# A change to a kernel

A Trainium2 kernel in raw Bass. Each change is traced through the code before it is run; then its result is given, and at the end why.

## The inputs

From the reference program:

~~~python
D_MODEL = 1024
BATCH = 1
SEQ = 1024
DEPTH = 1
MIX_WIDTH = 512
N_BRANCH = 4
MLA_HEADS = 8
QK_NOPE = 64
QK_ROPE = 32
V_HEAD = 64
Q_LORA = 384
KV_LORA = 256
ROPE_THETA = 10000.0
Q_BLOCK = 128
POOL_WINDOWS = (2, 4, 8, 16)
POOL_GROUP = MIX_WIDTH // 4
SSD_HEADS = 8
SSD_HEADDIM = 64
SSD_GROUPS = 2
SSD_STATE = 64
SSD_CHUNK = 128
CONV_WIDTH = 4
SSD_XBC = SSD_HEADS * SSD_HEADDIM + 2 * SSD_GROUPS * SSD_STATE
LRU_BLOCKS = 8
LRU_BLOCK = MIX_WIDTH // LRU_BLOCKS
LRU_C = 8.0
D_FF = 4 * D_MODEL
PLE_DIM = 256
EPS = 1e-6
SPLIT_SIZES = (Q_LORA, KV_LORA, QK_ROPE,
               MIX_WIDTH,
               MIX_WIDTH, SSD_XBC, SSD_HEADS,
               MIX_WIDTH, MIX_WIDTH,
               N_BRANCH * D_MODEL)
IN_COLS = sum(SPLIT_SIZES)
GRID_W = 64
CTX_LEN = 256
CHUNK = 64
GLA_HEADS = 4
GLA_DK = 64
GLA_DV = 128
GLA_GATE_RANK = 16
GLA_GATE_TAU = 16.0
RET_HEADS = 4
RET_DK = 128
RET_DV = 128
RET_GAMMA_EXP0 = 5
ROPE_BASE = 10000.0
N_EXPERTS = 16
EXPERT_FF = 1408
def setup_inputs(seed=0):
    out = dict(first_inputs(seed))
    for name, value in second_inputs(seed + 1).items():
        if name != "x":
            out[name + "_2"] = value
    return out
def setup_inputs(seed=0):
    import zlib
    import numpy as np
    out = dict(_drawn_inputs(seed))
    spreads = {}
    factors = {'q_norm': 8.0,
     'kv_norm': 8.0,
     'ssd_conv_b': 7.222,
     'lru_conv_b': 3.253,
     'lru_b_a': 64.0,
     'lru_b_i': 64.0,
     'g_ple': 7.845,
     'norm1_w_2': 4.745,
     'gla_gate_b_2': 5.283,
     'gla_norm_w_2': 8.0,
     'ret_norm_w_2': 8.0,
     'norm2_w_2': 6.914}
    for name, (base, spread) in spreads.items():
        noise = np.random.default_rng([zlib.crc32(name.encode()), seed]).standard_normal(out[name].shape)
        drawn = base * np.exp(spread * noise) if base else spread * noise
        out[name] = jnp.asarray(drawn.astype(out[name].dtype))
    for name, factor in factors.items():
        out[name] = (out[name] * factor).astype(out[name].dtype)
    return out
~~~

## The kernel

This version passes the check below. Parts that the changes do not touch are left out, as marked.

~~~python
from contextlib import ExitStack
import numpy as np
import concourse.bass as bass
from concourse import mybir
F32 = mybir.dt.float32
F32R = mybir.dt.float32r
I32 = mybir.dt.int32
U32 = mybir.dt.uint32
ALU = mybir.AluOpType
AF = mybir.ActivationFunctionType
AX = mybir.AxisListType
EPS = 1e-6
T = 1024
S = 1280
# ... lines 15 to 20 left out
def offsets(table):
    out, at = {}, 0
# ... lines 23 to 31 left out
        self.at, self.holder, self.strict = {}, {}, False
# ... lines 33 to 36 left out
    def bank(self, b, *event):
        was = self.holder.get(b, ("none",))
        self.holder[b] = event
        return self(*was)
# ... lines 41 to 43 left out
    def up(self, *event):
        self.n += self.by
        if event:
            self.count.at[event] = (self.sem, self.n)
        return self.sem, self.by
# ... lines 49 to 55 left out
    def wait_ge(self, sem, value):
        return self
    def then_inc(self, sem, by):
        return self
# ... lines 60 to 67 left out
        self.gen, self.at, self.u = gen, at, 0
    def fill(self, n, *point, least=0):
        for _ in range(n):
# ... lines 71 to 73 left out
        self.at[point] = self.u
# ... lines 75 to 77 left out
        self.at[point] = 10 ** 6
# ... lines 79 to 81 left out
        self.at[point] = self.u
class Follow:
    def __init__(self, gen, at):
        self.gen, self.at, self.u = gen, at, 0
# ... lines 86 to 90 left out
def program(nc, I, out):
    ctx = ExitStack()
    on = Count()
# ... lines 94 to 97 left out
    def dma_sem(name):
        return sem("dma_" + name, 16)
    base = {}
    def sb(name, n, dt=F32, c=ctx, p=128):
        base[name] = nc.sbuf_base
        return c.enter_context(nc.sbuf_tensor(name, [p, n], dt))[:, :]
    def scratch(name, shape):
        return nc.dram_tensor(name, shape, F32, kind="Internal").ap()
    D_u = scratch("D_u", [22, 128, T])
    D_g = scratch("D_g", [32, 128, T])
    D_y = scratch("D_y", [16, 128, T])
    D_dt = scratch("D_dt", [8, T])
    D_xb = scratch("D_xb", [8, 128, T])
    D_v = scratch("D_v", [29, 128, 1280])
    D_o = scratch("D_o", [8, 128, T])
# ... lines 113 to 118 stand in the diff
    warm = sb("warm", 1)
    bank = [ctx.enter_context(nc.psum_tensor(f"bank{i}", [128, 512], F32))[:, :] for i in range(8)]
    def pr(name, i=0, n=1):
        return par[:, PO[name][0] + i:PO[name][0] + i + n]
    def cn(name, a=0, b=None):
        o, n = CO[name]
        src, o = (con, o) if o < NCON1 else (con2[0], o - NCON1)
        return src[:, o + a:o + (n if b is None else b)]
    ident, ones = cn("ident"), cn("ones")
    def half(h):
        return slice(h * 512, h * 512 + 512)
# ... lines 130 to 134 left out
    WH, WL = sb("WH", 2048, F32R), sb("WL", 2048, F32R)
    WR = sb("WR", 3 * 1024)
    stg = sb("stg", 2048)
    res = sb("res", 8 * T)
    aq2 = sb("aq2", 2 * T)
    acq, ac2 = aq2[:, 0:T], aq2[:, T:2 * T]
    md = sb("md", 96)
    mod = md.rearrange("p (m s) -> p m s", s=2)
    cs_ = sb("cs_", 24)
    cf = sb("cf", 16)
    sb("XH_pad", 8, c=c1)
    XH, XL = sb("XH", 8 * T, F32R, c1), sb("XL", 8 * T, F32R, c1)
    first = on.first = sem("first").sem
    def xc(j):
        return res[:, j * T:(j + 1) * T]
    def xs(size, hi=None, lo=None, off=0):
        hi, lo = (XH, XL) if hi is None else (hi, lo)
# ... lines 152 to 165 stand in the diff
    def w_load(e, n):
        if n >= NT:
            return
        src, K = tiles[n]
        if n >= 3:
            e.wait_ge(*on("w_lo", n - 3))
        e.dma_start(WR[:, n % 3 * 1024:n % 3 * 1024 + K * 128], src).then_inc(*w_raw[n % 3].up("w_raw", n))
    def w_split_hi(e, n):
        if n >= NT:
            return
        m = tiles[n][1] * 128
        raw, hi = WR[:, n % 3 * 1024:n % 3 * 1024 + m], WH[:, n % 2 * 1024:n % 2 * 1024 + m]
        if n >= 2:
            e.wait_ge(*on("w_used", n - 2))
        e.wait_ge(*on("w_raw", n))
        e.activation(hi, raw, AF.Copy).then_inc(*w_hi.up("w_hi", n))
    def w_split_lo(e, n):
        if n >= NT:
            return
        m = tiles[n][1] * 128
        raw, hi = WR[:, n % 3 * 1024:n % 3 * 1024 + m], WH[:, n % 2 * 1024:n % 2 * 1024 + m]
        e.wait_ge(*on("w_hi", n))
        e.tensor_tensor(WL[:, n % 2 * 1024:n % 2 * 1024 + m], raw, hi.bitcast(F32), ALU.subtract).then_inc(
            *w_lo.up("w_lo", n))
    def gemm_steps(e, n, x, a, b, bk, last, at_k=None):
        K, j = tiles[n][1], n % 2 * 1024
        e.wait_ge(*on("w_lo", n))
        for k in range(K):
            whi, wlo = (w[:, j + k * 128:j + k * 128 + 128] for w in (WH, WL))
            xhi, xlo = x(k, a, b)
# ... lines 196 to 205 left out
    def gemm(*args):
        for _ in gemm_steps(*args):
            pass
# ... lines 209 to 235 left out
    sq = sb("sq", 2 * T, c=c0)
# ... lines 237 to 518 left out
        e.activation(cosT, tB, AF.Sin, scale=0.5).then_inc(*mla_act.up("mla.trig"))
# ... lines 520 to 596 left out
        V = mla_dve
# ... lines 598 to 664 left out
        for _ in steps:
            pass
    def attention_scale_dve(e, i, u):
        V = mla_dve
# ... lines 669 to 685 left out
        V = mla_dve
# ... lines 687 to 703 left out
        e.activation(t1, t1, AF.Exp, scale=-1.0).then_inc(*A.up(*key, "exp"))
# ... lines 705 to 729 left out
        for _ in log1p_steps(*args):
# ... lines 731 to 891 left out
        V = ssd_dve
# ... lines 893 to 907 left out
        A = ssd_act
# ... lines 909 to 962 left out
        V = ssd_dve
# ... lines 964 to 1032 left out
        V = ssd_dve
# ... lines 1034 to 1101 left out
        A = lru_act
# ... lines 1103 to 1132 left out
        V = lru_dve
# ... lines 1134 to 1213 left out
    def pool_act(e, st):
        for g in range(4):
            st.upto("pool", g)
            for k in range(2):
# ... lines 1218 to 1220 left out
                e.activation(tj(yo, g % 2)[:, half(k)], bank[B_S[g % 2][k]][:, :], AF.Copy,
                             scale=pr("pool_scale", g)).then_inc(*pl_act.up("pl.y", g, k))
    def pool_dve(e, st):
        V = pl_dve
# ... lines 1225 to 1247 left out
    YH, YL = sb("YH", 8 * T, F32R, c2), sb("YL", 8 * T, F32R, c2)
# ... lines 1249 to 1254 left out
    br_act, br_dve, br_pool = sem("act_branch"), sem("dve_branch"), sem("pool_branch")
    ff_pe, ff_act, ff_dve, ff_pool = sem("pe_ff"), sem("act_ff"), sem("dve_ff"), sem("pool_ff")
    pl2_act, pl2_dve, pl2_pool = sem("act_ple"), sem("dve_ple"), sem("pool_ple")
    d_gate = [dma_sem(f"gate{i}") for i in range(3)]
    d_yin = [dma_sem(f"y_in{i}") for i in range(4)]
# ... lines 1260 to 1265 stand in the diff
        return stg[:, i % 2 * 512:i % 2 * 512 + 512]
    rN = stg[:, T:2 * T]
    def y_ready(e, b):
# ... lines 1269 to 1278 left out
    def branch_sp(e):
# ... lines 1280 to 1294 left out
        for m in range(8):
            for h in range(2):
# ... lines 1297 to 1303 stand in the diff
            e.wait_ge(*on("br.ylo", n - 4))
        e.dma_start(tj(yr, n % 4), D_y[n]).then_inc(*d_yin[n % 4].up("br.y", n))
    def branch_pe(e):
        for n in range(32):
            b, m = divmod(n, 8)
            off = b % 2 * 4 * T
            for h in range(2):
                bk = (2 * n + h) % 8
                e.wait_ge(*on.bank(bk, "br.ev", n, h))
                gemm(e, 60 + n, xs(T, off=off), h * 512, h * 512 + 512, bk, h == 1,
                     (lambda k: e.wait_ge(*on("br.ylo", 4 * b + k))) if m + h == 0 else None)
        for m in range(8):
            for h in range(2):
                bk = (2 * m + h) % 8
                e.wait_ge(*on.bank(bk, "wo.ev", m, h))
                gemm(e, N_OUT + m, xs(T), h * 512, h * 512 + 512, bk, h == 1,
                     (lambda k: e.wait_ge(*on("wo.lo", h, k))) if m == 0 else None)
    def branch_y_act(e, b, j):
# ... lines 1322 to 1326 left out
        e.activation(XH[:, o:o + T], tj(yr, n % 4), AF.Copy).then_inc(*br_act.up("br.yhi", n))
    def branch_act(e):
# ... lines 1329 to 1338 left out
        for h in range(2):
            for j in range(8):
                o = j * T + h * 512
                e.wait_ge(*on("br.acc", 24 + j, h))
                e.wait_ge(*on("w_used", 91))
# ... lines 1344 to 1353 stand in the diff
        e.activation(YH[:, o:o + 512], xc(m)[:, half(h)], AF.Copy, scale=pr(gain, m)).then_inc(*A.up(nxt + ".hi", h, m))
    def next_lo(e, V, nxt, gain, m, h):
        o = m * T + h * 512
        e.wait_ge(*on(nxt + ".hi", h, m))
        e.scalar_tensor_tensor(YL[:, o:o + 512], xc(m)[:, half(h)], pr(gain, m), YH[:, o:o + 512].bitcast(F32),
                               ALU.mult, ALU.subtract).then_inc(*V.up(nxt + ".lo", h, m))
    def sum_sq_act(e, A, key, m, h):
        q = 2 * m + h
        e.wait_ge(*on(key + ".res", m, h))
        if m:
            if q >= 6:
                e.wait_ge(*on(key + ".q_free", q - 4))
            e.activation(q_slot(q), xc(m)[:, half(h)], AF.Square).then_inc(*A.up(key + ".sq", m, h))
        else:
            e.activation(acq[:, half(h)], xc(m)[:, half(h)], AF.Square).then_inc(*A.up(key + ".sq", m, h))
    def branch_dve(e):
        V = br_dve
# ... lines 1371 to 1380 left out
        for n in range(32):
# ... lines 1382 to 1386 left out
            for h in range(2):
                bk = (2 * n + h) % 8
# ... lines 1389 to 1397 left out
        def low(h, j):
            if j % 2 == 0:
                o = j * T + h * 512
                e.wait_ge(*on("wo.hi", h, j))
                e.tensor_tensor(XL[:, o:o + 512], mrg[:, o:o + 512], XH[:, o:o + 512].bitcast(F32),
                                ALU.subtract).then_inc(*V.up("wo.lo", h, j))
# ... lines 1404 to 1406 left out
        for m in range(8):
            for h in range(2):
                e.wait_ge(*on("gemm", N_OUT + m, h * 512))
                e.wait_ge(*on("wo.x", m, h))
                e.scalar_tensor_tensor(xc(m)[:, half(h)], bank[(2 * m + h) % 8][:, :], 0.5, ac2[:, half(h)],
                                       ALU.mult, ALU.add).then_inc(*V.up("wo.ev", m, h))
                on.at["wo.res", m, h] = on.at["wo.ev", m, h]
# ... lines 1414 to 1420 stand in the diff
        if 2 <= q < 16:
            e.wait_ge(*on(key + ".sq", q // 2, q % 2))
            a = acq[:, half(q % 2)]
            e.tensor_tensor(a, a, q_slot(q), ALU.add).then_inc(*V.up(key + ".q_free", q))
            on.at[key + ".sum",] = on.at[key + ".q_free", q]
    def branch_pool(e):
        for n in range(32):
            w_split_lo(e, 62 + n)
        for h in range(2):
            for j in range(1, 8, 2):
                o = j * T + h * 512
                e.wait_ge(*on("wo.hi", h, j))
# ... lines 1433 to 1466 stand in the diff
                        e.wait_ge(*on("ada.diag", i))
                        e.wait_ge(*on.bank(4 + 2 * i + h, "ada.ev", 47, i))
                        for k in range(4):
                            o = (4 * h + k) * 128
# ... lines 1471 to 1564 stand in the diff
        for t in range(16):
            w_load(e, N_PLE + t + 3)
    def ple_pe(e):
        for m in range(8):
            for two in range(2):
                if two and m == 0:
                    e.wait_ge(*on("ple.plo", 3))
                for h in range(2):
                    bk = (4 * m + 2 * two + h) % 8
                    e.wait_ge(*on.bank(bk, "ple.ev", m, two, h))
                    gemm(e, N_PLE + 2 * m + two, xs(T, PH, PL) if two else xs(T, YH, YL), h * 512, h * 512 + 512, bk,
                         h == 1, (lambda k: e.wait_ge(*on("ple.lo", h, k))) if m == 0 and not two else None)
# ... lines 1577 to 1579 left out
        A = pl2_act
# ... lines 1581 to 1606 left out
    def ple_dve(e):
        V = pl2_dve
# ... lines 1609 to 1618 left out
        for m in range(8):
# ... lines 1620 to 1627 left out
            for h in range(2):
                q, rs = q_slot(h), xc(m)[:, half(h)]
                e.wait_ge(*on("ple.tanh", m, h))
                e.wait_ge(*on("gemm", N_PLE + 2 * m + 1, h * 512))
# ... lines 1632 to 1634 left out
                e.scalar_tensor_tensor(rs, q, 0.5, rs, ALU.mult, ALU.add).then_inc(*V.up("ple.res", m, h))
# ... lines 1636 to 1638 left out
    def ple_pool(e):
        for t in range(16):
            w_split_lo(e, N_PLE + t + 2)
# ... lines 1642 to 1644 left out
    XH2, XL2 = sb("XH2", 8 * S, F32R, cX), sb("XL2", 8 * S, F32R, cX)
    hb_, cx = sb("hb_", 2 * T, c=c2), sb("cx", 8 * 256, c=c2)
    rc_, rr_, gc = sb("rc_", 768, c=c2), sb("rr_", T, c=c2), sb("gc", 8, c=c2)
# ... lines 1648 to 1655 stand in the diff
    IN2_UNITS = [(n, k) for n in range(29) for k in range(len(SEG[n]))]
    IN2_UNITS[:4] = [(0, 0), (1, 0), (0, 1), (1, 1)]
    def in2_bank(n, s):
        return s % 2 + 2 * (n == 1)
    def upto_v(*ms):
        return sum(len(s) for s in SEG[:1 + max(1, *(order2.index(m) for m in ms))])
    def in2_pe(e):
        for u, (n, s) in enumerate(IN2_UNITS):
# ... lines 1664 to 1737 left out
    CX_SQ = {3: (ac2[:, 0:512], 0, 512), 5: (ac2[:, 512:1024], 512, 1024), 7: (rc_[:, 0:512], 1024, 1536),
             9: (rc_[:, 512:768], 1536, 1792), 11: (stg2[:, 1024:1280], 1792, 2048)}
    def fin_act(e, st):
        A = f_act
# ... lines 1742 to 1754 left out
        for i in range(16):
# ... lines 1756 to 1760 left out
            if i in CX_SQ:
                e.wait_ge(*on("cx"))
                to, a, b = CX_SQ[i]
# ... lines 1764 to 1777 left out
    def fin_dve(e, st):
        V = f_dve
# ... lines 1780 to 1816 left out
        for j in range(8):
# ... lines 1818 to 1822 left out
            e.tensor_scalar(cj, cj, mod[:, j, 1:2], None, ALU.add).then_inc(*V.up("cx.x", j))
            e.wait_ge(*on("cx.hi", j))
            e.tensor_tensor(XL2[:, j * S + T:j * S + S], cj, XH2[:, j * S + T:j * S + S].bitcast(F32),
                            ALU.subtract).then_inc(*V.up("cx.lo", j))
        for j in range(8):
            st.upto("xb", j)
            e.scalar_tensor_tensor(xc(j), xc(j), pr("g_final", j), acq, ALU.mult, ALU.mult).then_inc(*V.up("xb", j))
# ... lines 1830 to 1836 left out
    gz = [gke[:, 0:T], gST[:, 256:1280]]
    c.close()
# ... lines 1839 to 1845 stand in the diff
    RD = [(rc, d) for rc in range(2) for d in range(2)]
    def vtile(e, m):
# ... lines 1848 to 1851 left out
    def gla_sp(e, st):
# ... lines 1853 to 1855 left out
        e.dma_start(ggw[0:32, :], I["gla_gw"]).then_inc(*d_gla[0].up("gla.w"))
# ... lines 1857 to 1925 left out
    def gla_pe_(e, st):
        P = gla_pe
        for rc in range(2):
# ... lines 1929 to 1942 left out
            for d in range(2):
# ... lines 1944 to 1977 left out
                for k in range(2):
                    for a in range(2):
                        e.wait_ge(*on.bank(B_S[0][a], "gla.ST", rc, d, a, k))
                    for cc in range(4 * k, 4 * k + 4):
                        for a in range(2):
                            rs = slice(a * 64, a * 64 + 64)
# ... lines 1984 to 1989 left out
                for k in range(2):
# ... lines 1991 to 1994 left out
                    for cc in range(4 * k, 4 * k + 4):
# ... lines 1996 to 2000 left out
                        for a in range(2):
                            rs = slice(a * 64, a * 64 + 64)
# ... lines 2003 to 2012 left out
        A = gla_act
# ... lines 2014 to 2082 left out
    def gla_dve_(e, st):
        V = gla_dve
        join(e, "fin")
        for rc in range(2):
# ... lines 2087 to 2092 left out
            for d in range(2):
# ... lines 2094 to 2103 left out
                for cc in range(10):
                    lo, hi = cc * 128, cc * 128 + 128
# ... lines 2106 to 2205 left out
    for i in range(2):
        k0, v0 = 20480 + i * S, 25856 + i * S
        rmem.append(dict(q=res[:, (2 + i) * T:(3 + i) * T], qs=res[:, (4 + i) * T:(5 + i) * T], k=RM[:, k0:k0 + S],
                         v=RM[:, v0:v0 + S], ks=stg[:, T:2 * T] if i else RM[:, 23040:24064],
                         g=res[:, (6 + i) * T:(7 + i) * T], o=(acq, ac2)[i],
                         keN=[rm(S) for d in range(2)], vN=rm(S), qe=[rm(T) for d in range(2)],
# ... lines 2212 to 2218 stand in the diff
        M, D = rmem[i], d_ret[i]
        for x in names:
            tile_ = {"q": 21, "qs": 21, "k": 13, "ks": 13, "v": 17, "g": 25}[x] + h
            vtile(e, tile_)
            if x in ("qs", "ks"):
# ... lines 2224 to 2228 left out
    def ret_first_sp(e, part):
        if part == 0:
            e.wait_ge(*on("gla.ov", 1, 1, 1, 1))
            e.dma_start(rC, I["rope2"][0]).then_inc(*d_rope.up())
            e.dma_start(rS, I["rope2"][1]).then_inc(*d_rope.up("ret.rope"))
# ... lines 2234 to 2319 left out
        for n0, n in G8:
# ... lines 2321 to 2348 left out
        A = ret_act
# ... lines 2350 to 2433 left out
        V, M = ret_dve, rmem[h % 2]
# ... lines 2435 to 2443 left out
        V = ret_dve
# ... lines 2445 to 2520 left out
        V, Ss = ret_dve, rmem[h % 2]["Ss"]
# ... lines 2522 to 2524 left out
        for n0, n in G8:
# ... lines 2526 to 2543 left out
        V, M = ret_dve, rmem[h % 2]
# ... lines 2545 to 2653 left out
        A = o2_act
# ... lines 2655 to 2672 left out
        e.activation(rs8, rs8, AF.Exp, scale=-0.5).then_inc(*A.up("out2.r8"))
# ... lines 2674 to 2691 left out
        V = o2_dve
# ... lines 2693 to 2846 left out
        lo = EL[n % NR]
# ... lines 2848 to 2860 left out
        lo = EL[n % NR]
# ... lines 2862 to 2909 left out
        A = x_act
# ... lines 2911 to 2964 left out
        V = x_dve
# ... lines 2966 to 3094 left out
        for _ in inproj_pool(e):
# ... lines 3096 to 3099 left out
        for _ in in2_pool(e):
# ... lines 3101 to 3128 left out
    on.holder = {}
    on.strict = True
    block = ctx.enter_context(nc.Block())
    @block.tensor
    def _(e):
        pe_program(e)
    @block.scalar
    def _(e):
        act_program(e)
    @block.vector
    def _(e):
        dve_program(e)
    @block.gpsimd
    def _(e):
        pool_program(e)
    @block.sync
    def _(e):
# ... lines 3146 to 3150 left out
def layout(x, **A):
    L = {}
# ... lines 3153 to 3175 left out
    L["w_ukv"] = np.concatenate([kn, vv], 1)
    wl = np.zeros((2, 4, 128, 128), f)
    for s, n in enumerate(("lru_w_a", "lru_w_i")):
        for b in range(8):
            o = (b % 2) * 64
            wl[s, b // 2, o:o + 64, o:o + 64] = A[n][0, b]
    L["w_lru"] = np.ascontiguousarray(wl.reshape(8, 128, 128).transpose(1, 0, 2)).reshape(128, 1024)
# ... lines 3183 to 3189 stand in the diff
    L["w_ada"] = np.ascontiguousarray(A["w_ada_2"][0].T.reshape(48, 128, 1024))
    L["fnorm"] = np.ascontiguousarray(A["final_norm_w_2"][None])
    L["ctxT"] = np.ascontiguousarray(A["ctx_2"][0].T.reshape(8, 128, 256).transpose(1, 0, 2)).reshape(128, 2048)
    w2 = A["w_in_2"][0]
    L["w_in2"] = tile(np.concatenate([w2[:, 1024:1056], np.zeros((1024, 96), f), w2[:, 256:512], w2[:, 512:1024],
# ... lines 3195 to 3207 left out
    def cut(w, widths, K):
        w = w.reshape(16, K, 128, -1)
        out, at = [], 0
# ... lines 3211 to 3278 left out
def kernel(**inputs):
# ... lines 3280 to 3283 left out
    L = layout(**{k: _np.asarray(v) for k, v in inputs.items()})
    nc = _bacc.Bacc("TRN2", target_bir_lowering=False, num_devices=1)
    arrays, I = {}, {}
    for name, a in L.items():
        a = _np.ascontiguousarray(a)
        arrays[f"in_{name}_dram"] = a
        I[name] = nc.dram_tensor(f"in_{name}_dram", a.shape, _mybir.dt.from_np(a.dtype), kind="ExternalInput").ap()
# ... lines 3291 to 3294 left out
~~~

## The check

Each version is built for the chip and then run in the instruction-level simulator with its race detector on. The run must end, and the outputs must be finite and agree with the reference within bounds. A version can fail by a data race, a semaphore race, a deadlock, NaN or inf, wrong values, a read of memory that it has not written, or a refusal by the build. The simulator fills memory that was never written with NaN and refuses most reads of bytes that still belong to an earlier tile.

## Change 1, to the kernel above

~~~diff
--- before.py
+++ after.py
@@ -113,6 +113,7 @@
     D_h = scratch("D_h", [T, 1024])
     D_m5 = scratch("D_m5", [1, 1024])
     D_acc = scratch("D_acc", [T, 1024])
+    D_f = scratch("D_f", [32, 128, T])
     par = sb("par", NPAR)
     con = sb("con", NCON1)
     con2 = [None]
@@ -152,14 +153,12 @@
         return lambda k, a, b: (hi[:, off + k * size + a:off + k * size + b], lo[:, off + k * size + a:off + k * size + b])
     tiles = [(I["w_in"][m], 8) for m in range(60)]
     tiles += [(I["w_branch"][m], 4) for m in range(32)] + [(I["w_out"][m], 8) for m in range(8)]
-    for f in range(9):
-        tiles += [(I["w_ff1"][4 * f + j], 8) for j in range(4)] if f < 8 else []
-        tiles += [(I["w_ff2"][8 * (f - 1) + m], 4) for m in range(8)] if f else []
+    tiles += [(I["w_ff2"][t], 8) for t in range(32)]
     tiles += [x_ for m in range(8) for x_ in ((I["w_ple_gate"][m], 8), (I["w_ple"][m], 2))]
     order2 = [7, 9, 10, 11, 1, 3, 4, 0, 8, 2, 5, 6, 12, 13, 14, 17, 18, 21, 22, 15, 16, 19, 20, 23, 24, *range(25, 29)]
     N_IN2 = len(tiles)
     tiles += [(I["w_in2"][m], 8) for m in order2] + [(I["w_out2"][m], 8) for m in range(8)]
-    N_OUT, N_FF, N_PLE, N_OUT2 = 92, 100, 196, N_IN2 + 29
+    N_OUT, N_FF, N_PLE, N_OUT2 = 92, 100, 132, N_IN2 + 29
     NT = len(tiles)
     w_raw = [dma_sem(f"w_raw{i}") for i in range(3)]
     w_hi, w_lo, w_used = sem("w_hi"), sem("w_lo"), sem("w_used")
@@ -1260,6 +1259,10 @@
     d_xin = [dma_sem(f"x_in{i}") for i in range(2)]
     d_ada = [dma_sem(f"ada{i}") for i in range(2)]
     d_p = dma_sem("p_in")
+    d_v = [dma_sem(f"v_out{i}") for i in range(2)]
+    d_xb = [dma_sem(f"xb_out{i}") for i in range(4)]
+    d_o = [dma_sem(f"o_out{i}") for i in range(4)]
+    d_ret = [{x: dma_sem(f"ret{i}{x}") for x in ("q", "qs", "k", "ks", "v", "g")} for i in range(2)]
     def q_slot(i):
         return stg[:, i % 4 * 512:i % 4 * 512 + 512]
     def f_slot(i):
@@ -1297,7 +1300,10 @@
                 if m:
                     e.wait_ge(*on("wo.ev", m - 1, h))
                 e.dma_start(ac2[:, half(h)], I["xT"][m][:, half(h)]).then_inc(*d_xin[h].up("wo.x", m, h))
-            w_load(e, N_OUT + m + 3)
+            if m < 5:
+                w_load(e, N_OUT + m + 3)
+            if m == 6:
+                up_load(e, 0)
     def branch_y_sp(e, b, j):
         n = 4 * b + j
         if n >= 4:
@@ -1344,10 +1350,16 @@
                 e.activation(XH[:, o:o + 512], mrg[:, o:o + 512], AF.Copy).then_inc(*br_act.up("wo.hi", h, j))
         e.wait_ge(*on("wo.lo", 1, 7))
         for m in range(8):
-            w_split_hi(e, N_OUT + m + 2)
+            if m < 6:
+                w_split_hi(e, N_OUT + m + 2)
             for h in range(2):
-                next_hi(e, br_act, "wo", "ff", "g_mlp", m, h)
+                block_hi(e, m, h)
                 sum_sq_act(e, br_act, "wo", m, h)
+                if m >= 4 and h == 1:
+                    factor_hi(e, 2, m - 4)
+                if m == 7 and h == 0:
+                    up_hi(e, 0, 0)
+                    up_hi(e, 0, 1)
     def next_hi(e, A, key, nxt, gain, m, h):
         o = m * T + h * 512
         e.wait_ge(*on(key + ".res", m, h))
@@ -1414,7 +1426,12 @@
                 sum_sq_dve(e, V, "wo", m, h)
                 if m + h == 0:
                     e.wait_ge(*on("wo.lo", 1, 7))
-                next_lo(e, V, "ff", "g_mlp", m, h)
+                block_lo(e, m, h)
+                if m >= 4 and h == 1:
+                    factor_sum(e, 2, m - 4)
+                if m == 7 and h == 0:
+                    up_sum(e, 0, 0)
+                    up_sum(e, 0, 1)
         sum_sq_dve(e, V, "wo", 8, 0)
     def sum_sq_dve(e, V, key, m, h, lag=1):
         q = 2 * m + h - lag
@@ -1433,34 +1450,218 @@
                 e.tensor_tensor(XL[:, o:o + 512], mrg[:, o:o + 512], XH[:, o:o + 512].bitcast(F32),
                                 ALU.subtract).then_inc(*br_pool.up("wo.lo", h, j))
         for m in range(8):
-            w_split_lo(e, N_OUT + m + 2)
+            if m < 6:
+                w_split_lo(e, N_OUT + m + 2)
+            if m >= 4:
+                if m == 7:
+                    up_lo(e, 0, 0)
+                    up_lo(e, 0, 1)
+                factor_lo(e, br_pool, 2, m - 4)
     def norm_pe(e, key):
         e.wait_ge(*on(key[0] + ".sum"))
         rstd_pe(e, acq, T, (6, 7), (key[1],))
-    FF = []
-    for f in range(9):
-        FF += [(f, 0, j) for j in range(4)] if f < 8 else []
-        FF += [(f - 1, 1, m) for m in range(8)] if f else []
     NORM_FF, NORM_PLE = ("wo", "ff"), ("ff", "ple")
+    def up_bank(n, i):
+        return (7 * n + i) % 8
+    def placed(name, addr, n, dt=F32):
+        return nc.alloc_sbuf_tensor_at(name, [128, n], dt, offset=addr)[:, :]
+    def addr(name):
+        return -(-base[name] // 32) * 32
+    xa, ya = addr("XH"), addr("YH")
+    FACTOR_AT = (ya + 8192, ya, ya + 16384, xa, xa + 16384, xa + 32768, xa + 49152)
+    FH = [placed(f"FH{i}", a_, 2048, F32R) for i, a_ in enumerate(FACTOR_AT)]
+    FACTOR_LOW = [a_ + (32768 if i < 3 else 8192) for i, a_ in enumerate(FACTOR_AT)]
+    FL = [placed(f"FL{i}", a_, 2048, F32R) for i, a_ in enumerate(FACTOR_LOW)]
+    FS = [placed(f"FS{i}", a_, 2048) for i, a_ in enumerate(FACTOR_LOW)]
+    y11, y22 = placed("y11", ya + 24576, 2048), placed("y22", ya + 57344, 2048)
+    def quarter(a, k):
+        return a[:, k * 512:k * 512 + 512]
+    k2 = quarter(y11, 3)
+    h_slots = [quarter(y11, 0), quarter(y11, 1), quarter(y11, 2), *(quarter(y22, k) for k in range(4))]
+    h_last = [quarter(placed("h_last", xa, 2048), k) for k in range(4)]
+    kept = (quarter(stg, 0), quarter(stg, 1), k2)
+    a21, a22, a11, a12 = (quarter(WR, k) for k in range(4))
+    WRr, WLf, aqr = (placed("WRr", addr("WR") + 8192, 1024, F32R), placed("WLf", addr("WL"), 2048),
+                     placed("aqr", addr("aq2"), 2048, F32R))
+    UH = [quarter(WH, 0), quarter(WH, 1), quarter(WH, 2), quarter(WH, 3), quarter(WRr, 0), quarter(aqr, 2), quarter(aqr, 0)]
+    UL = [quarter(WL, 0), quarter(WL, 1), quarter(WL, 2), quarter(WL, 3), quarter(WRr, 1), quarter(aqr, 3), quarter(aqr, 1)]
+    US = [quarter(WLf, 0), quarter(WLf, 1), quarter(WLf, 2), a11, a22, quarter(aq2, 3), quarter(aq2, 1)]
+    UP_SUM = {0: (a11, a12, ALU.add), 1: (a21, a22, ALU.add), 2: (a11, a22, ALU.add), 5: (a21, a11, ALU.subtract),
+              6: (a12, a22, ALU.subtract)}
+    d_up, d_fin = d_v, d_o + d_xb
+    d_fs_ = [*d_ret[0].values(), *d_ret[1].values()][:11]
+    def rN_(h):
+        return rN[:, half(h)]
+    UP_OUT = ((0, 1), (1, 0), (1, 1), (0, 0))
+    def up_slot(n, b):
+        return (h_last[b], 7 + b) if n == 15 else (h_slots[(4 * n + b) % 7], (4 * n + b) % 7)
+    def up_slot_free(e, n, b):
+        if n < 15 and 4 * n + b >= 7:
+            n0, b0 = divmod(4 * n + b - 7, 4)
+            e.wait_ge(*on("h.out", 2 * n0 + UP_OUT[b0][0], UP_OUT[b0][1]))
+        if n == 15:
+            e.wait_ge(*on("up.mm", 15, 3))
+    def up_load(e, n):
+        for t in range(2):
+            if n == 0:
+                e.wait_ge(*on("w_lo", (97, 99)[t]))
+            else:
+                e.wait_ge(*on("up.sum", n - 1, 6))
+                e.wait_ge(*on("up.lo", n - 1, 3 + t))
+            e.dma_start(WR[:, (1 - t) * 1024:(2 - t) * 1024], I["w_ff1"][2 * n + t]).then_inc(*d_up[t].up("up.raw", n, t))
+    def up_unit_free(e, n, i):
+        if n:
+            e.wait_ge(*on("up.mm", n - 1, i))
+        else:
+            e.wait_ge(*(on("w_used", 98), on("w_used", 98), on("w_used", 99), on("w_used", 99), on("w_lo", 98),
+                        on("wo.ev", 7, 1), on("ff", "sum", 1))[i])
+    def up_sum(e, n, i):
+        p, q, op = UP_SUM[i]
+        for t in range(2):
+            e.wait_ge(*on("up.raw", n, t))
+        up_unit_free(e, n, i)
+        e.tensor_tensor(US[i], p, q, op).then_inc(*ff_dve.up("up.sum", n, i))
+    def up_hi(e, n, i):
+        if i in UP_SUM:
+            e.wait_ge(*on("up.sum", n, i))
+        else:
+            e.wait_ge(*on("up.raw", n, i - 3))
+            up_unit_free(e, n, i)
+        e.activation(UH[i], US[i], AF.Copy).then_inc(*ff_act.up("up.hi", n, i))
+    def up_lo(e, n, i):
+        e.wait_ge(*on("up.hi", n, i))
+        e.tensor_tensor(UL[i], US[i], UH[i].bitcast(F32), ALU.subtract).then_inc(*ff_pool.up("up.lo", n, i))
+    def block_of(m, h):
+        return (1, m, y11) if m < 4 and h == 0 else (0, m - 4, y22) if m >= 4 and h == 1 else None
+    def block_hi(e, m, h):
+        if block_of(m, h):
+            i, k, raw = block_of(m, h)
+            e.wait_ge(*on("wo.res", m, h))
+            e.activation(quarter(raw, k), xc(m)[:, half(h)], AF.Copy, scale=pr("g_mlp", m)).then_inc(
+                *br_act.up("ff.y", i, k))
+            e.activation(quarter(FH[i], k), xc(m)[:, half(h)], AF.Copy, scale=pr("g_mlp", m)).then_inc(
+                *br_act.up("ff.phi", i, k))
+    def block_lo(e, m, h):
+        if block_of(m, h):
+            i, k, _ = block_of(m, h)
+            e.wait_ge(*on("ff.phi", i, k))
+            e.scalar_tensor_tensor(quarter(FL[i], k), xc(m)[:, half(h)], pr("g_mlp", m), quarter(FH[i], k).bitcast(F32),
+                                   ALU.mult, ALU.subtract).then_inc(*br_dve.up("ff.plo", i, k))
+    def factor_sum(e, i, k):
+        to = quarter(FS[i], k)
+        if i == 2:
+            e.wait_ge(*on("ff.y", 1, k))
+            e.wait_ge(*on("ff.y", 0, k))
+            e.tensor_tensor(to, quarter(y11, k), quarter(y22, k), ALU.add).then_inc(*br_dve.up("ff.psum", i, k))
+            return
+        m, h, raw, op = {3: (k, 1, y22, ALU.subtract), 4: (k + 4, 0, y11, ALU.subtract), 5: (k, 1, y11, ALU.add),
+                         6: (k + 4, 0, y22, ALU.add)}[i]
+        e.wait_ge(*on("w_used", 99))
+        e.scalar_tensor_tensor(to, xc(m)[:, half(h)], pr("g_mlp", m), quarter(raw, k), ALU.mult, op).then_inc(
+            *ff_dve.up("ff.psum", i, k))
+    def factor_hi(e, i, k):
+        e.wait_ge(*on("ff.psum", i, k))
+        e.activation(quarter(FH[i], k), quarter(FS[i], k), AF.Copy).then_inc(*(br_act if i == 2 else ff_act).up("ff.phi", i, k))
+    def factor_lo(e, s, i, k):
+        e.wait_ge(*on("ff.phi", i, k))
+        e.tensor_tensor(quarter(FL[i], k), quarter(FS[i], k), quarter(FH[i], k).bitcast(F32), ALU.subtract).then_inc(
+            *s.up("ff.plo", i, k))
+    DH, DL = (YH, XH), (YL, XL)
+    DS = (placed("YLf", addr("YL"), 8 * T), placed("XLf", addr("XL"), 8 * T))
+    def down_load(e, j):
+        q, k = divmod(j, 8)
+        if q == 0:
+            if k < 6:
+                e.wait_ge(*on("up.mm", 15, (1, 0, 2)[k // 2]))
+            else:
+                for b in range(8):
+                    n0, b0 = divmod(52 + b, 4)
+                    e.wait_ge(*on("h.out", 2 * n0 + UP_OUT[b0][0], UP_OUT[b0][1]))
+                e.wait_ge(*on("up.free", 15, 3))
+        elif q == 1:
+            e.wait_ge(*on("up.mm", 15, 6))
+            for o in UP_OUT:
+                e.wait_ge(*on("h.out", 30 + o[0], o[1]))
+        else:
+            e.wait_ge(*on("w_used", N_FF + 8 * q - 9))
+        for h in range(2):
+            e.wait_ge(*on("h.out", j, h))
+        e.dma_start(DS[q % 2][:, k * T:(k + 1) * T], D_f[j]).then_inc(*d_fin[k].up("h.in", j))
+    def down_hi(e, j):
+        q, k = divmod(j, 8)
+        e.wait_ge(*on("h.in", j))
+        e.activation(DH[q % 2][:, k * T:(k + 1) * T], DS[q % 2][:, k * T:(k + 1) * T], AF.Copy).then_inc(
+            *ff_act.up("ff.fhi", j))
+    def down_lo(e, s, j):
+        q, k = divmod(j, 8)
+        e.wait_ge(*on("ff.fhi", j))
+        e.tensor_tensor(DL[q % 2][:, k * T:(k + 1) * T], DS[q % 2][:, k * T:(k + 1) * T],
+                        DH[q % 2][:, k * T:(k + 1) * T].bitcast(F32), ALU.subtract).then_inc(*s.up("ff.flo", j))
     def ada_of(t):
-        m = (t + 1) - (t + 1) // 3 - 1
-        return m if (t + 1) % 3 and m < 48 else None
+        return range((t - 2) * 48 // 22, (t - 1) * 48 // 22) if 2 <= t < 24 else range(0)
+    def up_store(e, n, b):
+        t, h = UP_OUT[b]
+        to, i = up_slot(n, b)
+        e.wait_ge(*on("up.sq", n, b))
+        e.dma_start(D_f[2 * n + t][:, half(h)], to).then_inc(*d_fs_[i].up("h.out", 2 * n + t, h))
     def ff_sp(e):
+        for n in range(16):
+            if n < 15:
+                up_load(e, n + 1)
+            if n:
+                up_store(e, n - 1, 3)
+            if n < 15:
+                for b in range(3):
+                    up_store(e, n, b)
+        for t in (0, 2):
+            e.wait_ge(*on("up.sum", 15, 6))
+            for i in (3, 4):
+                e.wait_ge(*on("up.lo", 15, i))
+            w_load(e, N_FF + t)
+        for k in (2, 3, 0, 1, 4, 5):
+            down_load(e, k)
+        up_store(e, 15, 0)
+        for k in (6, 7):
+            down_load(e, k)
+        e.wait_ge(*on("up.mm", 15, 4))
+        w_load(e, N_FF + 1)
+        for b in range(1, 4):
+            up_store(e, 15, b)
         for i in range(2):
             e.wait_ge(*on("ada.bc", 1, 1))
             ada_load(e, 0, i)
-        for t in range(96):
-            m = ada_of(t)
-            if m is not None and m + 1 < 48:
-                for i in range(2):
-                    ada_load(e, m + 1, i)
+        for t in range(32):
+            q, m = divmod(t, 8)
+            for a in ada_of(t):
+                if a + 1 < 48:
+                    for i in range(2):
+                        ada_load(e, a + 1, i)
             w_load(e, N_FF + t + 3)
+            if q < 3:
+                down_load(e, 8 * q + 8 + m)
     def ada_load(e, m, i):
         if m:
             e.wait_ge(*on("ada.ev", m - 1, i))
         e.dma_start((ac2, acq)[i], I["w_ada"][m]).then_inc(*d_ada[i].up("ada", m, i))
     def ff_pe_(e):
-        for t, (f, two, m) in enumerate(FF):
+        for n in range(16):
+            for i in range(7):
+                bk = up_bank(n, i)
+                e.wait_ge(*on.bank(bk, "up.kept" if i < 3 else "up.free", n, i))
+                e.wait_ge(*on("up.lo", n, i))
+                for k in range(4):
+                    if n == 0:
+                        e.wait_ge(*on("ff.plo", i, k))
+                    whi, wlo = (w[i][:, k * 128:k * 128 + 128] for w in (UH, UL))
+                    xhi, xlo = quarter(FH[i], k), quarter(FL[i], k)
+                    e.matmul(bank[bk][:, :], whi, xhi, start=k == 0, stop=False)
+                    e.matmul(bank[bk][:, :], whi, xlo, start=False, stop=False)
+                    mm = e.matmul(bank[bk][:, :], wlo, xhi, start=False, stop=k == 3)
+                mm.then_inc(*ff_pe.up("up.mm", n, i))
+                if n + i == 0:
+                    norm_pe(e, NORM_FF)
+        for t in range(32):
+            q, m = divmod(t, 8)
             if t == 1:
                 for i in range(2):
                     for h in range(2):
@@ -1471,94 +1672,203 @@
                             mm = e.matmul(bank[4 + 2 * i + h][:, k * 128:k * 128 + 128], ones, (ac2, acq)[i][:, o:o + 128],
                                           start=True, stop=True)
                         mm.then_inc(*ff_pe.up("ada.bc", i, h))
-            x = xs(T, XH, XL, f % 2 * 4 * T) if two else xs(T, YH, YL)
-            if two and m == 0:
-                e.wait_ge(*on("ff.flo", f * 8 + 7))
             for h in range(2):
                 bk = (2 * t + h) % 4
                 e.wait_ge(*on.bank(bk, "ff.ev", t, h))
-                gemm(e, N_FF + t, x, h * 512, h * 512 + 512, bk, h == 1,
-                     (lambda k: e.wait_ge(*on("ff.lo", h, k))) if t == 0 else None)
-                if t + h == 0:
-                    norm_pe(e, NORM_FF)
+                gemm(e, N_FF + t, xs(T, DH[q % 2], DL[q % 2]), h * 512, h * 512 + 512, bk, h == 1,
+                     (lambda k: e.wait_ge(*on("ff.flo", 8 * q + k))) if m == 0 else None)
+    def up_keep(e, n, j):
+        if n == 0:
+            e.wait_ge(*(on("ff.psum", 5, 3) if j == 2 else on("wo.sum")))
+        else:
+            e.wait_ge(*on("up.free", n - 1, (6, 4, 3)[j]))
+        e.wait_ge(*on("up.mm", n, j))
+        e.activation(kept[j], bank[up_bank(n, j)][:, :], AF.Copy).then_inc(*ff_act.up("up.kept", n, j))
+    def up_square(e, n, b):
+        to, _ = up_slot(n, b)
+        e.wait_ge(*on("up.ev", n, b))
+        e.activation(to, to, AF.Square).then_inc(*ff_act.up("up.sq", n, b))
     def ff_act_(e):
         A = ff_act
+        for i in (2, 3, 4):
+            up_hi(e, 0, i)
+        for k in range(4):
+            factor_hi(e, 3, k)
+        up_keep(e, 0, 0)
+        for k in range(4):
+            factor_hi(e, 4, k)
+        up_keep(e, 0, 1)
         rstd_act(e, rN, 1024, T, (6, 7), ("ff",))
-        def hi(i):
-            f, j, h = i // 8, i % 8 // 2, i % 2
-            o = f % 2 * 4 * T + j * T + h * 512
-            e.wait_ge(*on("ff.sq", i))
-            if f >= 2 and i % 8 == 0:
-                e.wait_ge(*on("w_used", N_FF + FF.index((f - 2, 1, 7))))
-            e.activation(XH[:, o:o + 512], f_slot(i), AF.Copy).then_inc(*A.up("ff.fhi", i))
-        for t, (f, two, m) in enumerate(FF):
-            for h in range(2):
-                if not two:
-                    i = f * 8 + 2 * m + h
-                    e.wait_ge(*on("ff.ev", t, h))
-                    e.activation(f_slot(i), f_slot(i), AF.Square).then_inc(*A.up("ff.sq", i))
-                    hi(i)
-                elif f == 7:
+        up_hi(e, 0, 5)
+        for k in range(4):
+            factor_hi(e, 5, k)
+        up_hi(e, 0, 6)
+        for k in range(4):
+            factor_hi(e, 6, k)
+        for n in range(16):
+            if n:
+                up_keep(e, n, 0)
+                up_keep(e, n, 1)
+            up_keep(e, n, 2)
+            if n < 15:
+                for i in (0, 1, 2, 3):
+                    up_hi(e, n + 1, i)
+                up_square(e, n, 0)
+                up_hi(e, n + 1, 4)
+                up_square(e, n, 1)
+                up_hi(e, n + 1, 5)
+                up_square(e, n, 2)
+                up_square(e, n, 3)
+                up_hi(e, n + 1, 6)
+        e.wait_ge(*on("up.mm", 15, 1))
+        w_split_hi(e, N_FF)
+        for k in (2, 3, 0, 1):
+            down_hi(e, k)
+        up_square(e, 15, 0)
+        for k in (4, 5):
+            down_hi(e, k)
+        up_square(e, 15, 1)
+        for k in (6, 7):
+            down_hi(e, k)
+        up_square(e, 15, 2)
+        up_square(e, 15, 3)
+        e.wait_ge(*on("up.mm", 15, 3))
+        w_split_hi(e, N_FF + 1)
+        for t in range(32):
+            q, m = divmod(t, 8)
+            w_split_hi(e, N_FF + t + 2)
+            if q < 3:
+                down_hi(e, 8 * q + 8 + m)
+            else:
+                for h in range(2):
+                    if t == 24 and h == 0:
+                        e.wait_ge(*on("w_used", N_FF + 23))
                     next_hi(e, A, "ff", "ple", "g_ple", m, h)
                     sum_sq_act(e, A, "ff", m, h)
-            w_split_hi(e, N_FF + t + 2)
+    def up_first_dve(e):
+        V = ff_dve
+        up_sum(e, 0, 2)
+        for k in range(4):
+            factor_sum(e, 3, k)
+            if k:
+                factor_lo(e, V, 3, k - 1)
+        factor_sum(e, 4, 0)
+        factor_lo(e, V, 3, 3)
+        for k in range(1, 4):
+            factor_sum(e, 4, k)
+        up_sum(e, 0, 5)
+        for k in range(4):
+            factor_sum(e, 5, k)
+            if k:
+                factor_lo(e, V, 5, k - 1)
+        factor_sum(e, 6, 0)
+        factor_lo(e, V, 5, 3)
+        for k in range(1, 4):
+            factor_sum(e, 6, k)
+        up_sum(e, 0, 6)
     def ff_dve_(e):
         V = ff_dve
-        def lo(i):
-            f, j, h = i // 8, i % 8 // 2, i % 2
-            o = f % 2 * 4 * T + j * T + h * 512
-            e.wait_ge(*on("ff.fhi", i))
-            e.tensor_tensor(XL[:, o:o + 512], f_slot(i), XH[:, o:o + 512].bitcast(F32), ALU.subtract).then_inc(
-                *V.up("ff.flo", i))
-        for t, (f, two, m) in enumerate(FF):
-            if t == 0:
-                e.wait_ge(*on("a0.cv"))
-                e.wait_ge(*on("ff", "sum", 1))
-                for i in range(2):
-                    for k in range(8):
-                        e.tensor_scalar((ac2, acq)[i][:, k * 128:k * 128 + 128], ident, cf[:, 2 * k + i:2 * k + i + 1], None,
-                                        ALU.mult).then_inc(*V.up("ada.diag", i))
-            a = ada_of(t)
-            if a is not None:
-                for i in range(2):
-                    raw, to = (ac2, acq)[i], mod[:, a, i:i + 1]
-                    e.wait_ge(*on("ada", a, i))
-                    for h in range(2):
-                        e.wait_ge(*on("ada.bc", i, h))
-                        if h:
-                            e.wait_ge(*V.now)
-                        e.tensor_tensor_reduce(raw[:, half(h)], raw[:, half(h)], bank[4 + 2 * i + h][:, :], 1.0,
-                                               to if h else pr("b_ada", a), ALU.mult, ALU.add, to).then_inc(
-                            *V.up("ada.ev", a, i))
+        up_first_dve(e)
+        for n in range(16):
+            p3, p4, p5, p6 = (bank[up_bank(n, i)][:, :] for i in range(3, 7))
+            k0, k1, k2 = kept
+            def out_(b, p, k, free):
+                to = up_slot(n, b)[0]
+                e.wait_ge(*V.now)
+                e.tensor_tensor(to, p, k, ALU.add).then_inc(*V.up(*free))
+                e.wait_ge(*V.now)
+                e.scalar_tensor_tensor(to, to, 0.0, rN_(UP_OUT[b][1]), ALU.max, ALU.mult).then_inc(*V.up("up.ev", n, b))
+            if n < 15:
+                for i in (0, 1, 2):
+                    up_sum(e, n + 1, i)
+            else:
+                for k in (2, 3, 0, 1):
+                    down_lo(e, V, k)
+            for j in range(3):
+                e.wait_ge(*on("up.kept", n, j))
+            e.wait_ge(*on("up.mm", n, 3))
+            e.wait_ge(*on("ff", "rstd", 1))
+            up_slot_free(e, n, 0)
+            out_(0, p3, k0, ())
+            e.tensor_tensor(k0, k2, k0, ALU.subtract).then_inc(*V.up())
+            e.tensor_tensor(k2, k2, k1, ALU.subtract).then_inc(*V.up())
+            e.wait_ge(*V.now)
+            c22 = up_slot(n, 2)[0]
+            up_slot_free(e, n, 2)
+            e.tensor_tensor(c22, p3, k2, ALU.add).then_inc(*V.up("up.free", n, 3))
+            if n == 15:
+                for k in (4, 5):
+                    down_lo(e, V, k)
+            e.wait_ge(*on("up.mm", n, 4))
+            up_slot_free(e, n, 1)
+            out_(1, p4, k1, ())
+            e.tensor_tensor(k0, p4, k0, ALU.add).then_inc(*V.up("up.free", n, 4))
+            if n == 15:
+                for k in (6, 7):
+                    down_lo(e, V, k)
+            e.wait_ge(*on("up.mm", n, 5))
+            out_(2, p5, c22, ("up.free", n, 5))
+            if n < 15:
+                up_sum(e, n + 1, 5)
+            e.wait_ge(*on("up.mm", n, 6))
+            up_slot_free(e, n, 3)
+            out_(3, p6, k0, ("up.free", n, 6))
+            if n < 15:
+                up_sum(e, n + 1, 6)
+        e.wait_ge(*on("a0.cv"))
+        for i in range(2):
+            for k in range(8):
+                e.tensor_scalar((ac2, acq)[i][:, k * 128:k * 128 + 128], ident, cf[:, 2 * k + i:2 * k + i + 1], None,
+                                ALU.mult).then_inc(*V.up("ada.diag", i))
+        for t in range(32):
+            q, m = divmod(t, 8)
+            a = list(ada_of(t))
             for h in range(2):
-                if not two:
-                    i = f * 8 + 2 * m + h
-                    e.wait_ge(*on("gemm", N_FF + t, h * 512))
-                    e.wait_ge(*on("ff", "rstd", h))
-                    if i >= 2:
-                        e.wait_ge(*on("ff.flo", i - 2))
-                    e.scalar_tensor_tensor(f_slot(i), bank[(2 * t + h) % 4][:, :], 0.0, rN[:, half(h)], ALU.max,
-                                           ALU.mult).then_inc(*V.up("ff.ev", t, h))
-                    if i % 8:
-                        lo(i - 1)
-                    if i % 8 == 7:
-                        lo(i)
-                else:
-                    rs = xc(m)[:, half(h)]
-                    e.wait_ge(*on("gemm", N_FF + t, h * 512))
-                    e.tensor_tensor(rs, rs, bank[(2 * t + h) % 4][:, :], ALU.add).then_inc(*V.up("ff.ev", t, h))
-                    if f == 7:
-                        on.at["ff.res", m, h] = V.now
-                        sum_sq_dve(e, V, "ff", m, h)
-                        next_lo(e, V, "ple", "g_ple", m, h)
+                for i in a[h::2]:
+                    ada_dve(e, i)
+                rs = xc(m)[:, half(h)]
+                e.wait_ge(*on("gemm", N_FF + t, h * 512))
+                e.tensor_tensor(rs, rs, bank[(2 * t + h) % 4][:, :], ALU.add).then_inc(*V.up("ff.ev", t, h))
+                if q == 3:
+                    on.at["ff.res", m, h] = V.now
+                    sum_sq_dve(e, V, "ff", m, h)
+                    next_lo(e, V, "ple", "g_ple", m, h)
         sum_sq_dve(e, V, "ff", 8, 0)
         e.wait_ge(*V.now)
         for q in range(2):
             e.scalar_tensor_tensor(cs_[:, q * 8:q * 8 + 8], mod[:, 8:16, q], 1.0, pr("norm1", 0, 8), ALU.add,
                                    ALU.mult).then_inc(*V.up("cs"))
+    def ada_dve(e, a):
+        V = ff_dve
+        for i in range(2):
+            raw, to = (ac2, acq)[i], mod[:, a, i:i + 1]
+            e.wait_ge(*on("ada", a, i))
+            for h in range(2):
+                e.wait_ge(*on("ada.bc", i, h))
+                if h:
+                    e.wait_ge(*V.now)
+                e.tensor_tensor_reduce(raw[:, half(h)], raw[:, half(h)], bank[4 + 2 * i + h][:, :], 1.0,
+                                       to if h else pr("b_ada", a), ALU.mult, ALU.add, to).then_inc(
+                    *V.up("ada.ev", a, i))
     def ff_pool_(e):
-        for t in range(96):
+        up_lo(e, 0, 2)
+        up_lo(e, 0, 3)
+        for k in range(4):
+            factor_lo(e, ff_pool, 4, k)
+        up_lo(e, 0, 4)
+        up_lo(e, 0, 5)
+        for k in range(4):
+            factor_lo(e, ff_pool, 6, k)
+        up_lo(e, 0, 6)
+        for n in range(1, 16):
+            for i in range(7):
+                up_lo(e, n, i)
+        w_split_lo(e, N_FF)
+        w_split_lo(e, N_FF + 1)
+        for t in range(32):
             w_split_lo(e, N_FF + t + 2)
+            if t < 24:
+                down_lo(e, ff_pool, 8 + t)
     def ple_sp(e):
         join(e, "ff")
         e.dma_start(pT, I["pT"]).then_inc(*d_p.up("pT"))
@@ -1648,8 +1958,6 @@
     c2.close()
     f_pe, f_act, f_dve = sem("pe_fin"), sem("act_fin"), sem("dve_fin")
     d_con2, d_cx = dma_sem("con2"), dma_sem("cx")
-    d_v = [dma_sem(f"v_out{i}") for i in range(2)]
-    d_xb = [dma_sem(f"xb_out{i}") for i in range(4)]
     in2_at = {}
     i2_act, i2_dve = sem("act_in2"), sem("dve_in2")
     SEG = [[(0, 512), (512, 1024)] + ([(1024, 1280)] if m < 7 or 13 <= m < 21 else []) for m in order2]
@@ -1839,7 +2147,6 @@
     go2, ggw, gsm = aq2, stg[:, 0:512], stg[:, 512:560]
     gla_pe, gla_act, gla_dve = sem("pe_gla"), sem("act_gla"), sem("dve_gla")
     d_gla = [dma_sem(f"gla{i}") for i in range(5)] + d_x[0:1]
-    d_o = [dma_sem(f"o_out{i}") for i in range(4)]
     G10 = ((0, 4), (4, 4), (8, 2))
     G9 = ((0, 4), (4, 4), (8, 1))
     ORDERS = ([8, 9] + list(range(7)), [9, 8] + list(range(7, 0, -1)))
@@ -2212,7 +2519,6 @@
                          Ss=[rm(T) for d in range(2)], ST=rm(T), Dm=rm(640)))
     ret_pe, ret_act, ret_dve, ret_pool = sem("pe_ret"), sem("act_ret"), sem("dve_ret"), sem("pool_ret")
     d_rope = dma_sem("ret_rope")
-    d_ret = [{x: dma_sem(f"ret{i}{x}") for x in ("q", "qs", "k", "ks", "v", "g")} for i in range(2)]
     G8 = ((0, 4), (4, 4))
     def ret_load_sp(e, h, *names):
         i = h % 2
@@ -3183,7 +3489,7 @@
     L["w_branch"] = np.concatenate([tile(A["w_branch"][0, b]) for b in range(4)])
     L["w_out"] = tile(A["w_out"][0])
     L["w_ff1"] = tile(A["w_ff1"][0])
-    L["w_ff2"] = np.concatenate([tile(A["w_ff2"][0, q * 512:(q + 1) * 512]) for q in range(8)])
+    L["w_ff2"] = np.concatenate([tile(A["w_ff2"][0, q * 1024:(q + 1) * 1024]) for q in range(4)])
     L["w_ple_gate"] = tile(A["w_ple_gate"][0])
     L["w_ple"] = tile(A["w_ple"][0])
     L["pT"] = np.ascontiguousarray(A["p"][0, 0].T.reshape(2, 128, 1024).transpose(1, 0, 2)).reshape(128, 2048)
~~~

### Trace

1. The diff, hunk by hunk.
 - New DRAM scratch `D_f`.
 - Tile list: ff1 tiles leave, the ff2 tiles become 32 of K=8; `N_PLE` becomes 132.
 - `d_v`, `d_xb`, `d_o`, `d_ret` are declared earlier and shared.
 - SP: `w_load` stops at m=4, `up_load(0)` comes at m=6.
 - ACT, DVE and Pool in the branch: `next_hi`/`next_lo` become `block_*`, `factor_*`, `up_*`.
 - New buffers placed over XH/XL, YH/YL, WR, WL and aq2; a seven-product up projection.
 - The FF programs of SP, PE, ACT, DVE and Pool are rewritten, with the `ada` work rescheduled through `ada_of` and `ada_dve`.
 - Late semaphore declarations are removed; `w_ff2` is laid out in 4 blocks.

2. Tile numbers. 60+32+8 = 100 = `N_FF`, and 100+32 = 132 = `N_PLE`. Branch splits cover tiles 94 to 99 (m<6), loads 95 to 99 (m<5). These agree.

3. Is the algebra right? Units 0 to 6 pair (a11+a12)·y22, (a21+a22)·y11, (a11+a22)·(y11+y22), a11·(b12−y22), a22·(b21−y11), (a21−a11)·(b12+y11), (a12−a22)·(b21+y22). The outputs are p3+k0 at (0,1), p4+k1 at (1,0), p5+(p3+k2−k1) at (1,1) and p6+(p4+k2−k0) at (0,0). That is Strassen's product with `UP_OUT` matching each block, so the values close.

4. Placement. FH1, FH0, FH2 and y11 fill YH at 0, 8192, 16384, 24576; the lows and y22 fill YL likewise. Factors 3 to 6 fill XH/XL in 8192-byte steps up to 65536. No two overlap. Does a write to XH precede the last out-projection matmul? `e.wait_ge(*on("w_used", 99))` in `factor_sum` closes it. `base` already recorded addresses before the change.

5. First weights. `up_load(0)` overwrites WR slot 1 after `w_lo` 97 and slot 0 after `w_lo` 99 (97%3=1, 99%3=0). WRr is slot 2, whose tile 98 is covered by `on("w_lo", 98)`. UH quarters 0,1 wait for `w_used` 98 and quarters 2,3 for 99. Units 5 and 6 use aq2 after `wo.ev` 7,1 and `("ff","sum",1)`. All are guarded.

6. Banks. `up_bank(n,i)` is (7n+i)%8, so the previous user of (n,i) is (n−1,i−1). For n=1, i=4 that is (0,3), freed by `up.free` 0,3 after `c22` is read out. For i=3 it is `up.kept` (0,2). Bank 6 at n=0 follows the rstd use; the lines of `rstd_pe` are left out. `kept` slots wait for `up.free` (n−1, 6/4/3), which are the last reads of k0, k1, k2.

7. Up loop waits at n=1. DVE's `up_sum(2,0)` needs `up.raw` 2; SP's `up_load(2)` needs `up.sum(1,6)`, from the end of DVE's n=0, and `up.lo(1,3)`, `up.lo(1,4)`, whose ACT halves come at n=0. `up_slot_free(2,0)` needs entry 8−7=1, that is (0,1), already stored by SP at n=0. No cycle.

8. Handover at n=15. `h_last` lies on FH3 and waits for `up.mm` 15,3. Down loads of k 0,1 / 2,3 / 4,5 wait for products 1, 0, 2, matching FL1, FL0, FL2. Loads 6,7 wait for stores 52 to 59 and `up.free` 15,3. ACT squares (15,0), then does `down_hi` 4,5, squares (15,1), then does `down_hi` 6,7; DVE takes its halves in a matching order. This chain moves.

9. Could `d_fin[k]` receive a second DMA before its first has landed? SP first waits for `ada.bc` 1,1, which PE issues at t=1 after the gemm of t=0 has consumed `ff.flo` 0 to 7. The Trainium skill's DMA page warns of two DMAs in flight on one semaphore; here the first is known complete, so that closes.

10. Down loop. Quarter 2 loads wait for `w_used` N_FF+7, quarter 3 for N_FF+15. At t=8 ACT's `w_split_hi(110)` waits for `w_used` 108, and that gemm needs halves 8 to 15, made at t=0 to 7. No cycle there.

11. The `ada` work. `ada_of(t)` is `range((t - 2) * 48 // 22, (t - 1) * 48 // 22)`. t=2 gives 0,1; t=3 gives 2,3; t=6 gives 8,9 (192//22=8, 240//22=10). t=7 gives 240//22=10 to 288//22=13: three indices, 10, 11, 12. The last, t=23, gives 1008//22=45 to 48: also three.

12. In what order does DVE take three? `for i in a[h::2]: ada_dve(e, i)` gives, at h=0, `a[0::2]` = 10, 12, and at h=1, `a[1::2]` = 11. For two indices the order is ascending, so t=2 to 6 run.

13. May 12 precede 11? There is one buffer per i, `(ac2, acq)[i]`. SP's `ada_load(12, i)` first executes `e.wait_ge(*on("ada.ev", m - 1, i))`, that is `ada.ev` 11. DVE's `ada_dve(12)` first executes `e.wait_ge(*on("ada", a, i))`, the load of 12. `ada.ev` 11 is incremented only by `ada_dve(11)`, later in DVE's stream, at h=1 of t=7.

14. Can anything else satisfy either wait? `d_ada[i]` counts one DMA per index, so index 12 needs the thirteenth load, and only twelve can be issued. `ada.ev` 11 is a count on `ff_dve` above the increments of 12, since `up` numbers them in emission order. Loads for i=0 and i=1 use separate semaphores and neither helps.

15. So at t=7 SP issues load 11 after `ada.ev` 10, then stands before load 12. DVE finishes index 10 and stands before index 12. DVE's `ff.ev` 7 is never raised, so PE, ACT and Pool stop behind it. The DMA queues' timing plays no part: it holds on every schedule.

16. Weighing: the memory guards and semaphore reuse traced in steps 4 to 10 close as far as printed. The `ada` order is a certain cycle between SP and DVE at down tile 7, reached before any output. The forecast is a deadlock.

Verdict before the run: it deadlocks (chance of passing: 3 in 100).

### Result

The version deadlocked.

~~~text
DeadlockException: Deadlock detected!
simulate(): machine quiescent with 24 timeline(s) still parked — deadlock:
  core 0 I-22105: parked on SemWait { wait: SyncWait { sync_type: semaphore, id: 185, ant_name: Some("dma_xb_out3"), wait_mode: sem_ge_imm, wait_value: Some(32), wait_reg: None }, receive_overhead_ns: 8 }
  core 0 I-27620: parked on SemWait { wait: SyncWait { sync_type: semaphore, id: 177, ant_name: Some("dma_ada0"), wait_mode: sem_ge_imm, wait_value: Some(208), wait_reg: None }, receive_overhead_ns: 11 }
  core 0 I-31273: parked on SemWait { wait: SyncWait { sync_type: semaphore, id: 162, ant_name: Some("act_ff"), wait_mode: sem_ge_imm, wait_value: Some(256), wait_reg: None }, receive_overhead_ns: 35 }
[cut]
~~~

## Trying a fix

Steps 11 to 15 found it. DVE's `dma_ada0` wait of 208 is 13·16, the load of index 12; `dma_xb_out3` at 32 is ACT's `h.in` 15, which SP has not reached. A repair that leaves SP's loads as they are must keep each tile's indices ascending across both halves.

~~~diff
--- before.py
+++ after.py
@@ -1825,5 +1825,5 @@
             a = list(ada_of(t))
             for h in range(2):
-                for i in a[h::2]:
+                for i in (a[1:] if h else a[:1]):
                     ada_dve(e, i)
                 rs = xc(m)[:, half(h)]
~~~

DVE now takes 10, then 11 and 12, as SP loads them; tiles with two indices stay unchanged. Index 47 still ends at t=23, before `acq` is reused at t=24, and no count or buffer changes. SP waits for `ada.ev` 12 before its next weight load, but those run three tiles ahead. The remaining risk is a fault in the unexecuted third and fourth down quarters or in later phases that share the semaphores. Chance of passing: 82 in 100.

The patched version passed the check.

The pass confirms the ascending order and the chain of waits; the later phases also ran clean, though the patched version was not run on a chip. The patch cures the cycle and gives up nothing of the change. The only other printed loop over these indices, SP's `for a in ada_of(t)`, is already ascending. The try's "no count or buffer changes" holds for the totals only: on tiles with three indices the counts recorded for the last two indices' `ada.ev` and for `ff.ev` of h=0 move with the emission order. The forecast's "unexecuted third and fourth down quarters" is short by one: the second, from t=8, had not completed a tile in the failing run either.

## Why change 1 failed

The deciding rule comes from the code: a semaphore wait holds until its count, and here each of the two counts lies behind the other wait. In the kernel before the change each t carried at most one index, so the DVE's order could not differ from the load order. A chip would hang too, since the Trainium skill's page on hangs names unsatisfiable semaphore waits as a cause; not run there.

The trace in hindsight. The trace's forecast of a deadlock was right. Steps 11 to 14 decided it, and the printed wait for the thirteenth load confirms them.

Step 15 is false in "so PE, ACT and Pool stop behind it". SP stops before `down_load(15)`, so ACT waits for `h.in` 15 and PE for `ff.flo` 15 at t=8. Bank 2, evacuated at t=7 h=0, is next wanted at t=9.

Step 6 is false in "the previous user of (n,i) is (n−1,i−1)" for i=0, where it is (n−2,6). It is also false in "which are the last reads of k0, k1, k2": `up.free` 4 marks `k0 = p4 + k0`, issued after k1's last read.

Step 6 rested on the left-out `rstd_pe` lines. The patched version's pass settles the doubts on memory and semaphore reuse for the simulator only.

To carry over. When a change lets one loop trip handle several indices of a buffer whose next load waits for the previous index, list the consumer's order for each number of indices that a trip can carry, here three as well as two, and compare it with the load order.
